# A change to a kernel

A Trainium2 kernel in Tile. Each change is traced through the code before it is run; then its result is given, and at the end why.

## The inputs

From the reference program:

~~~python
D_MODEL = 1024
BATCH = 1
SEQ = 2048
DEPTH = 2
GRID_W = 64
CTX_LEN = 256
N_GROUPS = 4
BRANCH_W = D_MODEL // N_GROUPS
D_MIX = N_GROUPS * BRANCH_W
HEAD_DIM = 64
EPS = 1e-6
ROPE_BASE = 10000.0
GLA_HEADS = BRANCH_W // HEAD_DIM
GLA_DV = HEAD_DIM
GLA_DK = HEAD_DIM // 2
GLA_RANK = 16
GLA_TAU = 16.0
GLA_CHUNK = 64
FNET_GROUPS = 4
FNET_GW = BRANCH_W // FNET_GROUPS
SWA_HEADS = BRANCH_W // HEAD_DIM
SWA_KV_HEADS = 2
SWA_GROUP = SWA_HEADS // SWA_KV_HEADS
SWA_WINDOW = 128
SWA_BLOCK = 128
NA_HEADS = BRANCH_W // HEAD_DIM
NA_KH_MAX = 8
NA_KW = 16
PROJ_WIDTH = (4 * GLA_HEADS * GLA_DK + 2 * GLA_RANK + 2 * BRANCH_W
              + 2 * BRANCH_W
              + 2 * BRANCH_W + 2 * SWA_KV_HEADS * HEAD_DIM
              + 4 * BRANCH_W)
kernel_name = "hybrid_parallel_group_flow_trunk"
_drawn_inputs = setup_inputs
def setup_inputs(seed: int = 0) -> dict:
    key = jax.random.key(seed)
    ks = jax.random.split(key, 20)
    def nrm(k, shape, s):
        return jax.random.normal(k, shape, jnp.float32) * s
    return {
        "x": nrm(ks[0], (BATCH, SEQ, D_MODEL), 1.0),
        "c": nrm(ks[1], (BATCH, D_MODEL), 1.0),
        "ctx": nrm(ks[2], (BATCH, CTX_LEN, D_MODEL), 1.0),
        "c_ctx": nrm(ks[3], (D_MODEL,), 1.0),
        "norm_w": 1.0 + nrm(ks[4], (DEPTH, D_MODEL), 0.02),
        "ada_w": nrm(ks[5], (DEPTH, D_MODEL, 3 * D_MODEL), 0.5 * D_MODEL ** -0.5),
        "ada_b": nrm(ks[6], (DEPTH, 3 * D_MODEL), 0.02),
        "w_in": nrm(ks[7], (DEPTH, D_MODEL, PROJ_WIDTH), D_MODEL ** -0.5),
        "w_out": nrm(ks[8], (DEPTH, D_MIX, D_MODEL), D_MIX ** -0.5),
        "gla_dec_w": nrm(ks[9], (DEPTH, 2, GLA_RANK, GLA_HEADS * GLA_DK), GLA_RANK ** -0.5),
        "gla_dec_b": nrm(ks[10], (DEPTH, 2, GLA_HEADS * GLA_DK), 0.5),
        "gla_out_norm": 1.0 + nrm(ks[11], (DEPTH, GLA_DV), 0.02),
        "fnet_w": nrm(ks[12], (DEPTH, BRANCH_W, BRANCH_W), BRANCH_W ** -0.5),
        "swa_q_norm": 1.0 + nrm(ks[13], (DEPTH, HEAD_DIM), 0.02),
        "swa_k_norm": 1.0 + nrm(ks[14], (DEPTH, HEAD_DIM), 0.02),
        "swa_sink": nrm(ks[15], (DEPTH, SWA_HEADS), 0.5),
        "na_q_norm": 1.0 + nrm(ks[16], (DEPTH, HEAD_DIM), 0.02),
        "na_k_norm": 1.0 + nrm(ks[17], (DEPTH, HEAD_DIM), 0.02),
        "na_rel_bias": nrm(ks[18], (DEPTH, NA_HEADS, 2 * NA_KH_MAX - 1, 2 * NA_KW - 1), 0.1),
    }
def setup_inputs(seed=0):
    import zlib
    import numpy as np
    out = dict(_drawn_inputs(seed))
    spreads = {}
    factors = {'ctx': 3.676,
     'norm_w': 8.0,
     'ada_b': 3.374,
     'gla_out_norm': 8.0,
     'swa_q_norm': 8.0,
     'swa_k_norm': 8.0,
     'swa_sink': 8.0,
     'na_q_norm': 8.0,
     'na_k_norm': 8.0,
     'na_rel_bias': 8.0}
    for name, (base, spread) in spreads.items():
        noise = np.random.default_rng([zlib.crc32(name.encode()), seed]).standard_normal(out[name].shape)
        drawn = base * np.exp(spread * noise) if base else spread * noise
        out[name] = __import__('jax').numpy.asarray(drawn.astype(out[name].dtype))
    for name, factor in factors.items():
        out[name] = (out[name] * factor).astype(out[name].dtype)
    return out
~~~

## The kernel

This version passes the check below. Parts that the changes do not touch are left out, as marked.

~~~python
from contextlib import ExitStack
import numpy as np
import concourse.bass as bass
import concourse.tile as tile
from concourse import mybir
F32 = mybir.dt.float32
F32R = mybir.dt.float32r
U8 = mybir.dt.uint8
I32 = mybir.dt.int32
AF = mybir.ActivationFunctionType
ALU = mybir.AluOpType
PSUM = bass.MemoryType.PSUM
AX = mybir.AxisListType
D = 1024
KB = 8
SUB = 256
NSUB = 9
# ... lines 18 to 21 left out
HPB = 3
# ... lines 23 to 29 left out
CG_COL = (0, 8, 24, 32)
CG_TYPE = (0, 1, 1, 2)
class Kern:
# ... lines 33 to 36 left out
        if self.dbg is not None and any(name.startswith(d) for d in self.dbg):
# ... lines 38 to 40 left out
    def build(self, upto=99):
        nc, tc, a = self.nc, self.tc, self.a
        with ExitStack() as ctx:
            self.const = ctx.enter_context(tc.tile_pool(name="const", bufs=1))
            self.hp = ctx.enter_context(tc.tile_pool(name="hp", bufs=HPB))
            self.wp = ctx.enter_context(tc.tile_pool(name="wp", bufs=2))
            self.xp = ctx.enter_context(tc.tile_pool(name="xp", bufs=2))
            self.ev = ctx.enter_context(tc.tile_pool(name="ev", bufs=2))
            self.sm = ctx.enter_context(tc.tile_pool(name="sm", bufs=4))
            self.pp = ctx.enter_context(tc.tile_pool(name="pp", bufs=2, space=PSUM))
            self.pS = ctx.enter_context(tc.tile_pool(name="pS", bufs=1, space=PSUM))
            self.pm = ctx.enter_context(tc.tile_pool(name="pm", bufs=2, space=PSUM))
            self.py = ctx.enter_context(tc.tile_pool(name="py", bufs=1, space=PSUM))
            self.ph = ctx.enter_context(tc.tile_pool(name="ph", bufs=1, space=PSUM))
            self.consts()
            self.trunk()
    def cload(self, name, shape, src, dt=F32):
# ... lines 58 to 60 left out
    def consts(self):
        nc, a = self.nc, self.a
        nc.scalar.preload_act_table_set("exp_and_others")
        self.idn = self.cload("idn", [128, 128], a["idn"])
        self.ucum = self.cload("ucum", [128, 2, 128], a["ucum"])
        self.lmask = self.const.tile([128, 8, 128], U8, name="lmask")
        lm = self.xp.tile([128, 8, 128], F32, tag="xa", name="lm")
# ... lines 68 to 76 left out
    def layer_consts(self, L):
        nc, a = self.nc, self.a
        def bc(name, n, bufs=1):
            t = self.const.tile([128, n], F32, name=f"{name}_{L}", tag=name, bufs=bufs)
            nc.sync.dma_start(t, a[name][L].rearrange("(o d) -> o d", o=1).to_broadcast([128, n]))
            return t
        self.wcq, self.wck = bc("wcq", 256), bc("wck", 128)
        self.wdq, self.wdk = bc("wdq", 256), bc("wdk", 256)
        for w in (self.wcq, self.wdq):
            nc.vector.tensor_scalar(out=w, in0=w, scalar1=0.125, scalar2=None, op0=ALU.mult)
        self.won = bc("won", 256)
        ns = self.nsink[L] = bc("sink", 4, 2)
# ... lines 89 to 95 stand in the diff
        csb = pool.tile([128, 2, D], F32, name="csb", tag="csb", bufs=1)
        for i, nm in enumerate(("c", "c_ctx")):
            nc.sync.dma_start(csb[:, i], a[nm].rearrange("(o d) -> o d", o=1).to_broadcast([128, D]))
        nc.scalar.activation(out=csb, in_=csb, func=AF.Silu)
        for part in parts:
            lo, n = (0, 16) if part == 0 else (16, 8)
            acc = self.const.tile([128, n, 2], F32, name=f"ada{L}", tag=f"ada{part}", bufs=2)
            ab = self.const.tile([128, n], F32, name=f"adab{L}", tag=f"adab{part}", bufs=2)
            nc.sync.dma_start(ab, a["ada_b"][L][:, lo:lo + n])
            for b in range(n):
                for c in range(2):
# ... lines 107 to 109 left out
                    for s in range(2):
                        j = pool.tile([128, 512], F32, tag="adaj", name="adaj", bufs=1)
                        nc.vector.tensor_tensor_reduce(out=j, in0=w, in1=csb[:, s, cc], scale=1.0,
                                                       scalar=acc[:, b, s:s + 1] if c else 0.0,
                                                       op0=ALU.mult, op1=ALU.add, accum_out=acc[:, b, s:s + 1])
            nc.vector.tensor_tensor(out=acc, in0=acc, in1=ab.rearrange("p (b o) -> p b o", o=1).to_broadcast([128, n, 2]), op=ALU.add)
            if part == 0:
                nw = self.const.tile([128, 8], F32, name=f"nw{L}", tag="nw", bufs=2)
                nc.sync.dma_start(nw, a["norm_w"][L])
                am = self.const.tile([128, 8, 2], F32, name=f"am{L}", tag="am", bufs=2)
                nc.vector.scalar_tensor_tensor(out=am, in0=acc[:, 8:16], scalar=1.0,
                                               in1=nw.rearrange("p (b o) -> p b o", o=1).to_broadcast([128, 8, 2]),
# ... lines 122 to 127 stand in the diff
        ms = self.sm.tile([128, n], F32, tag=f"ms{n}{tag}", name="ms")
        nc.vector.tensor_scalar(out=ms, in0=ss, scalar1=scale, scalar2=EPS, op0=ALU.mult, op1=ALU.add)
# ... lines 130 to 145 stand in the diff
        return hi, lo
    def mm3(self, out, ah, al, bh, bl):
        nc = self.nc
        for k in range(KB):
# ... lines 150 to 156 stand in the diff
        st = 1 if s == 0 else 0
        for t in range(2):
            c = slice(t * 128, t * 128 + 128)
            x = self.xp.tile([128, KB, 128], F32, tag="xa", name="x")
            nc.sync.dma_start(x, self.xsrc[L][s][:, :, c])
            sq = self.xp.tile([128, KB, 128], F32, tag="xb", name="sq", bufs=1)
            nc.scalar.activation(out=sq, in_=x, func=AF.Square)
            nc.gpsimd.tensor_tensor(out=sq[:, 0:4], in0=sq[:, 0:4], in1=sq[:, 4:8], op=ALU.add)
            p1 = self.ph.tile([128, 512], F32, tag="h", name="p1")
            for k in range(4):
                nc.tensor.matmul(p1[:, 0:1], sq[:, k], self.ocol, start=(k == 0), stop=(k == 3))
            rs = self.rstd(p1[:, 0:1], 1, 1.0)
            rb = self.sm.tile([128, 128], F32, tag="rb", name="rb", bufs=2)
            nc.vector.tensor_copy(out=rb, in_=rs.to_broadcast([128, 128]))
            nc.tensor.matmul(p1[:, 128:256], rb, self.idn, start=True, stop=True)
            nc.vector.tensor_tensor(out=x, in0=x, in1=p1[:, 128:256].rearrange("p (o c) -> p o c", o=1).to_broadcast([128, KB, 128]), op=ALU.mult)
            for k in range(KB):
                nc.vector.tensor_scalar(out=x[:, k], in0=x[:, k], scalar1=self.mod[L, "am"][:, k, st:st + 1],
# ... lines 175 to 180 stand in the diff
        hh, hl = h
        wh, wl = w
        if name in ("aqk", "ag", "bg", "cg", "dg"):
            ps = self.pp.tile([128, 2, SUB], F32, tag="p", name="ps")
            for b in range(2):
                c = slice(b * 128, b * 128 + 128)
                self.mm3(ps[:, b], lambda k: wh[:, k, c], lambda k: wl[:, k, c], lambda k: hh[:, k], lambda k: hl[:, k])
            e = self.ev.tile([128, 2, SUB], F32, tag="e", name="ev")
            if name == "aqk":
                nc.scalar.activation(out=e[:, 1], in_=ps[:, 0], func=AF.Copy, scale=32.0 ** -0.5)
# ... lines 191 to 205 stand in the diff
            c = slice(t * 128, t * 128 + 128)
            self.mm3(ps[:, t], lambda k: hh[:, k, c], lambda k: hl[:, k, c], lambda k: wh[:, k], lambda k: wl[:, k])
        e = self.ev.tile([128, 2, SUB], F32, tag="e", name="ev")
        if name in ("av", "bv"):
            nc.scalar.copy(e, ps)
            nc.sync.dma_start((self.sav if name == "av" else self.sbv)[s], e)
        elif name == "dv":
            nc.scalar.copy(e, ps)
# ... lines 214 to 223 left out
    def split_t(self, e, n, dst, s, grid=False):
# ... lines 225 to 229 left out
        hi = self.ev.tile([128, 2, 256], F32R, tag="sq", name="th")
        lo = self.ev.tile([128, 2, 256], F32R, tag="e", name="tl")
# ... lines 232 to 278 left out
    def gla_fast(self, L, s, head, pool):
        nc = self.nc
        full = not (s == 0 and L == 1)
        kq, av, sa = head
# ... lines 283 to 294 left out
        A = pool.tile([128, 2, SUB], F32, tag="A", name="A", bufs=2)
        B = pool.tile([128, 2, SUB], F32, tag="B", name="B", bufs=2)
# ... lines 297 to 302 left out
        for t in range(2):
            T = 2 * s + t
            c = slice(t * 128, t * 128 + 128)
            rec = pool.tile([128, 2, 256], F32, tag="rec", name="rec", bufs=3)
            pk = self.pm.tile([128, 512], F32, tag="m", name="pk")
            for d in range(2):
                nc.tensor.transpose(pk[:, d * 128:d * 128 + 128], A[:, d, c], self.idn)
            ktt = pool.tile([128, 2, 128], F32, tag="ktt", name="ktt", bufs=2)
            nc.scalar.copy(ktt, pk[:, 0:256].rearrange("p (d c) -> p d c", d=2))
            pu = self.pm.tile([128, 2, 256], F32, tag="m", name="pu")
            for d in range(2):
                nc.tensor.matmul(pu[:, d], ktt[:, d], av[:, t], start=True, stop=True)
            uf = pool.tile([128, 256], F32, tag="uf", name="uf", bufs=2)
            for d, o in ((0, uf), (1, rec[:, 1])):
# ... lines 317 to 329 stand in the diff
                    sfe = pool.tile([128, 256], F32, tag="sfe", name="sfe", bufs=2)
                    nc.vector.tensor_scalar(out=sfe, in0=self.sf, scalar1=ee[:, t, 0:1], scalar2=None, op0=ALU.mult)
                    nc.tensor.matmul(po[:, 0:256], B[:, 0, c], sfe, start=True, stop=True)
                for h in range(4):
                    hc = slice(h * 64, h * 64 + 64)
                    nc.tensor.matmul(po[:, hc], P[:, h], av[:, t, hc], start=(self.sf is None), stop=True, skip_group_check=True)
                nc.scalar.copy(rec[:, 0], po[:, 0:256])
            sf = self.const.tile([128, 256], F32, tag="sf", name="sf", bufs=2)
# ... lines 338 to 347 left out
            nc.sync.dma_start(self.so[T][:, 640:642], ee[:, 2 + t])
    def gla_heads(self, subs, pool, bufs=2):
        nc = self.nc
        sa = pool.tile([128, len(subs), 2, 256], F32, tag="sa", name="sa", bufs=1)
        sr = pool.tile([128, len(subs), 2, 256], F32, tag="sr", name="sr", bufs=1)
        out = []
        for i, s in enumerate(subs):
            kq = pool.tile([128, 2, SUB], F32, tag="kq", name="kq", bufs=bufs)
# ... lines 356 to 364 stand in the diff
            nc.scalar.activation(out=sa[:, i], in_=pz, func=AF.Abs)
            nc.vector.tensor_scalar(out=sr[:, i], in0=pz, scalar1=-1.0, scalar2=0.0, op0=ALU.mult, op1=ALU.max)
            out.append((kq, av, sa[:, i]))
        nc.scalar.activation(out=sa, in_=sa, func=AF.Exp, scale=-1.0)
        nc.scalar.activation(out=sa, in_=sa, func=AF.Ln, bias=1.0)
        nc.gpsimd.tensor_tensor(out=sa, in0=sa, in1=sr, op=ALU.add)
        return out
    def gla_slow(self, L, s, pool):
        nc = self.nc
        full = not (s == 0 and L == 1)
        kq, av, sa = self.gla_heads([s], pool, 1)[0]
# ... lines 376 to 401 left out
        for t in range(2):
            c = slice(t * 128, t * 128 + 128)
            rec = pool.tile([128, 2, 256], F32, tag="rec", name="rec", bufs=2)
# ... lines 405 to 418 left out
        for t in range(2):
            T = 2 * s + t
            rec, uf = recs[t]
            if full:
                P = self.gla_scores(ab, kq, t, pool)
# ... lines 424 to 443 left out
    def gla_levels(self, kq, cum, pool):
        nc = self.nc
        ab = pool.tile([128, 8, 2, SUB], F32, tag="ab", name="ab", bufs=1)
        for i, b in enumerate(LEVELS):
            cf = cum[:, 0].rearrange("p (n f b) -> p n f b", f=2, b=b)
            cb = cum[:, 1].rearrange("p (n f b) -> p n f b", f=2, b=b)
# ... lines 450 to 453 left out
            xa = x[:, 0].rearrange("p (n f b) -> p n f b", f=2, b=b)
# ... lines 455 to 468 left out
    def gla_scores(self, ab, kq, t, pool):
        nc = self.nc
        c = slice(t * 128, t * 128 + 128)
        P = pool.tile([128, 4, 128], F32, tag="P", name="P", bufs=1)
        for g in range(2):
            for h in range(4):
                r = slice(32 * h, 32 * h + 32)
                ps = self.pm.tile([128, 4, 128], F32, tag="m", name="psl")
# ... lines 477 to 490 left out
    def gla_guard(self, L):
# ... lines 492 to 502 left out
        with tc.If(ok < 1):
            with tc.tile_pool(name=f"gs{L}", bufs=1) as pool:
                self.sf = None
                for s in range(NSUB):
                    self.gla_slow(L, s, pool)
    def gla_bwd(self, L, pool):
        nc = self.nc
# ... lines 510 to 516 stand in the diff
                nc.sync.dma_start(rec[:, 256:512], self.so[T][:, 256:512])
                nc.sync.dma_start(rec[:, 640:642], self.so[T][:, 640:642])
            if full:
# ... lines 520 to 526 stand in the diff
                sq = pool.tile([128, 256], F32, tag="bsq", name="bsq", bufs=2)
                nc.scalar.activation(out=sq, in_=o, func=AF.Square)
                ss = self.sm.tile([128, 4], F32, tag="gss", name="gss")
                nc.vector.tensor_reduce(out=ss, in_=sq.rearrange("p (h d) -> p h d", d=64), op=ALU.add, axis=AX.X)
                rs = self.rstd(ss, 4, 1.0 / 64, "g")
                nc.gpsimd.tensor_tensor(out=o, in0=o, in1=self.won, op=ALU.mult)
                nc.vector.tensor_tensor(out=sq.rearrange("p (h d) -> p h d", d=64), in0=o.rearrange("p (h d) -> p h d", d=64),
                                        in1=rs.rearrange("p (h o) -> p h o", o=1).to_broadcast([128, 4, 64]), op=ALU.mult)
# ... lines 535 to 541 stand in the diff
            if sb is None:
                nc.vector.tensor_copy(out=s2, in_=rec[:, 256:512])
            else:
                nc.vector.scalar_tensor_tensor(out=s2, in0=sb, scalar=rec[:, 641:642], in1=rec[:, 256:512], op0=ALU.mult, op1=ALU.add)
            sb = s2
    def fnet(self, L, pool, ctx):
        nc, a = self.nc, self.a
        nk = 2 if ctx else 9
        wf = pool.tile([128, 2, 256], F32, tag="wf", name="wf", bufs=1)
        nc.sync.dma_start(wf, a["fnet_w"][L])
        cs64 = pool.tile([128, 2, 128], F32, tag="cs64", name="cs64", bufs=1)
# ... lines 553 to 559 stand in the diff
        XT = pool.tile([128, 2, 2, 9, 128], F32, tag="XT", name="XT", bufs=1)
        for cb in range(2):
            cc = slice(cb * 128, cb * 128 + 128)
            if ctx:
                v = pool.tile([128, 16, 128], F32, tag="v", name="v", bufs=1)
                nc.sync.dma_start(v[:, 0:2], self.sbv[0][:, :, cc])
                w = pool.tile([128, 16, 128], F32, tag="sd", name="sd", bufs=1)
                nc.vector.tensor_tensor(out=w[:, 0], in0=v[:, 0], in1=v[:, 1], op=ALU.add)
                nc.vector.tensor_tensor(out=w[:, 1], in0=v[:, 0], in1=v[:, 1], op=ALU.subtract)
# ... lines 569 to 599 stand in the diff
                if not ctx and lo < 8:
                    m0 = max(lo, 1)
                    nc.vector.tensor_tensor(out=yv[:, 16 - m0:16 - hi:-1, ::-1], in0=pa[0][:, m0 - lo:], in1=bs[:, m0 - lo:], op=ALU.subtract)
            if ctx:
                nc.sync.dma_start(self.y[L][1][0][:, ob], yT[:, 0:256])
            else:
                for s in range(1, 9):
                    nc.sync.dma_start(self.y[L][1][s][:, ob], yT[:, (s - 1) * 256:s * 256])
    def fft16(self, pool, cc):
# ... lines 609 to 613 left out
        sd = pool.tile([128, 16, 128], F32, tag="sd", name="sd", bufs=1)
# ... lines 615 to 671 left out
    def load_q(self, pool, src, n):
# ... lines 673 to 682 left out
        for q, st, ss in parts:
            for x in ss:
                for o in range(2):
                    self.nc.sync.dma_start(x[64 * o:64 * o + 64], src(d))
                d += 1
            self.nc.scalar.copy(q, st)
# ... lines 689 to 695 stand in the diff
    def attend(self, pool, qa, qb, h, kloc, nloc, kc, bias, nsink=None, split=False):
        nc = self.nc
        n, a0 = nloc + 256, 512 - nloc
        p = self.pS.tile([128, 1024], F32, tag="s", name="pse")
        for lo, hi, k in ((a0, 512, kloc), (512, 768, kc)):
            if hi > lo:
                nc.tensor.matmul(p[:, lo:hi], qa[:, h], k, start=True, stop=False)
                nc.tensor.matmul(p[:, lo:hi], qb[:, h], k, start=False, stop=True)
        S = pool.tile([128, 772], F32, tag="S", name="S", bufs=3)
        m = self.sm.tile([128, 4], F32, tag="am", name="am", bufs=6)
        so, pi = S[:, 0:n], p[:, a0:768]
        if split:
            so, pi = (x.rearrange("p (a b) -> p a b", a=2) for x in (so, pi))
        nc.vector.tensor_tensor_reduce(out=so, in0=pi, in1=bias, scale=-1.0, scalar=3e38 if nsink is None else nsink,
                                       op0=ALU.add, op1=ALU.min, accum_out=m[:, 0:1])
        w = n
        if nsink is not None:
            nc.gpsimd.tensor_copy(out=S[:, n:n + 1], in_=nsink)
# ... lines 714 to 728 stand in the diff
    def pipeline(self, items, lead=2, early=5):
        n = len(items)
        res = [None] * n
        for i in range(-early, n + lead):
            if i + early < n and items[i + early][0] is not None:
                items[i + early][0]()
            if 0 <= i < n:
                res[i] = items[i][1]()
            if i >= lead:
                items[i - lead][2](res[i - lead])
    def kv_tiles(self, pool, kt, vt, h0, t0, n):
# ... lines 740 to 742 left out
        if n:
            kst = pool.tile([128, 2, 1024], F32R, tag="kst", name="kst", bufs=2)
            self.load_k(pool, kst, kt, h0, t0, n)
        vc = pool.tile([128, 2, 2, 128], F32R, tag="vc", name="vc", bufs=1)
        for c in range(2):
            self.load_v(pool, vc[:, c], vt[c * 128:c * 128 + 128, h0 * 64:h0 * 64 + 128])
        return kc, vc, kst
    def head_out(self, pool, st, i, S, vs, out):
        nc = self.nc
        if i == 0:
# ... lines 753 to 759 stand in the diff
        nc.scalar.copy(half, py[64:128])
        nc.vector.tensor_tensor(out=half, in0=py[0:64], in1=half, op=ALU.add)
        hv = half.rearrange("p a (r c) -> p a r c", c=out.shape[-1])
        nc.gpsimd.tensor_tensor(out=out, in0=hv[:, 0], in1=hv[:, 1], op=ALU.add)
    def swa(self, L, pool, jobs):
# ... lines 765 to 767 left out
        lat = [j for j in jobs if j >= 0]
# ... lines 769 to 773 left out
        def front(j, h):
# ... lines 775 to 784 left out
            vs = [vc[:, c, g] for c in range(2)]
# ... lines 786 to 788 left out
            k0, k1 = (b0 - base) * 128, (b1 - base + 1) * 128
# ... lines 790 to 792 left out
            S = self.attend(pool, qa, qb, h, kst[:, g, k0:k1], k1 - k0, kc[:, g], bias, ns, j == 15)
# ... lines 794 to 803 left out
    def na(self, L, pool, rg):
# ... lines 805 to 812 left out
        def front(hp, cg, i):
            c0 = CG_COL[cg]
            kc, vc, kst = st[hp]
            if i == 0:
                st["q"] = self.load_q(pool, lambda d: grid[d].rearrange("(h d) a b c -> d h a b c", d=64)[:, 2 * hp:2 * hp + 2, rg, cg], 2)
                vs = []
                for n in range(ng):
                    vd = pool.tile([128, 2, 128], F32R, tag="vd", name="vd", bufs=10)
                    src = svd[256 + (r0 + 4 * n) * 64:256 + (r0 + 4 * n + 4) * 64].rearrange("(r c) d -> r c d", c=64)
# ... lines 822 to 830 left out
            kv = kst[:, i].rearrange("p (r c) -> p r c", c=64)[:, 0:r1 - r0, c0:c0 + 32]
            S = self.attend(pool, qa, qb, i, kv, nloc, kc[:, i], st["b", i][:, a0:768])
# ... lines 833 to 843 left out
    def na_ctx_rows(self, L, pool):
# ... lines 845 to 849 left out
        def front(hp, t, i):
            if i == 0:
                st["q"] = self.load_q(pool, lambda d: sqd[d].rearrange("(h d) t -> d h t", d=64)[:, 2 * hp:2 * hp + 2, t * 128:t * 128 + 128], 2)
            kc, vc, _ = st[hp]
# ... lines 854 to 863 left out
    def prep_mix(self, L, s):
        nc = self.nc
        hh = self.hp.tile([128, KB, SUB], F32R, tag="hh", name="mh")
        hl = self.hp.tile([128, KB, SUB], F32R, tag="hl", name="ml")
        for t in range(2):
            c = slice(t * 128, t * 128 + 128)
            g = self.xp.tile([128, KB, 128], F32, tag="xa", name="g")
            y = self.xp.tile([128, KB, 128], F32, tag="xb", name="y", bufs=1)
# ... lines 872 to 878 stand in the diff
        return hh, hl
    def out_proj(self, L, subs):
        nc, a = self.nc, self.a
        with self.tc.high_priority():
            mix = {s: self.prep_mix(L, s) for s in subs}
        for j in range(4):
            with self.tc.high_priority():
                wh, wl = self.load_w(a["w_out"][L, j])
            for s in subs:
                st = 1 if s == 0 else 0
                hh, hl = mix[s]
                ps = self.pp.tile([128, 2, SUB], F32, tag="p", name="pso")
                for b in range(2):
                    c = slice(b * 128, b * 128 + 128)
                    self.mm3(ps[:, b], lambda k: wh[:, k, c], lambda k: wl[:, k, c], lambda k: hh[:, k], lambda k: hl[:, k])
                x = self.ev.tile([128, 2, SUB], F32, tag="sq", name="xo")
                nc.sync.dma_start(x, self.xsrc[L][s][:, 2 * j:2 * j + 2])
                for b in range(2):
                    nc.vector.scalar_tensor_tensor(out=x[:, b], in0=ps[:, b], scalar=self.mod[L, "gm"][:, 2 * j + b, st:st + 1], in1=x[:, b], op0=ALU.mult, op1=ALU.add)
                nc.sync.dma_start(self.xdst[L][s][:, 2 * j:2 * j + 2], x)
    def scratch(self, L):
        a = self.a
        sc = lambda n, shp: [self.scr(f"{n}{L}_{i}", shp) for i in range(NSUB)]
        if L == 0:
            self.xsrc[L] = [a["xin"][s] for s in range(NSUB)]
            self.xdst[L] = sc("x", [128, KB, SUB])
# ... lines 905 to 912 stand in the diff
        self.svc, self.svd = self.scr(f"vc{L}", [NT * 128, 128]), self.scr(f"vd{L}", [NT * 128, 256])
        self.so = [self.scr(f"so{L}_{i}", [128, 644]) for i in range(NT)]
        self.sg[L] = [sc(f"g{m}", [128, 2, SUB]) for m in range(4)]
        self.y[L] = [sc(f"y{m}", [128, 2, SUB]) for m in range(4)]
        self.sf = None
# ... lines 918 to 937 stand in the diff
    def mix_a(self, L, subs, extra=None):
        with self.tc.tile_pool(name=f"ga{L}_{subs[0]}", bufs=2) as p:
            heads = self.gla_heads(subs, p, 3)
            for s, hd in zip(subs, heads):
                self.gla_fast(L, s, hd, p)
            if extra is not None:
                self.ada(*extra, p)
# ... lines 945 to 968 stand in the diff
            self.layer_consts(L)
            if L == 0:
                with tc.tile_pool(name="ada0", bufs=2) as p, tc.high_priority():
# ... lines 972 to 1001 stand in the diff
    A = {}
    xa = np.concatenate([np.asarray(i["ctx"])[0], np.asarray(i["x"])[0]], 0)
    A["xin"] = _ci(xa.reshape(NSUB, SUB, KB, 128).transpose(0, 3, 2, 1))
    A["c"] = _ci(np.asarray(i["c"])[0])
    A["c_ctx"] = _ci(np.asarray(i["c_ctx"]))
    A["norm_w"] = _ci(np.asarray(i["norm_w"]).reshape(2, KB, 128).transpose(0, 2, 1))
    A["ada_b"] = _ci(np.asarray(i["ada_b"]).reshape(2, 24, 128).transpose(0, 2, 1))
    A["ada_w"] = _ci(np.asarray(i["ada_w"]).transpose(0, 2, 1).reshape(2, 24, 128, D))
    w = np.asarray(i["w_in"])
    def blk(cols):
        return w[:, :, cols].reshape(2, KB, 128, -1).transpose(0, 2, 1, 3)
    A["w_lr"] = _ci(blk(np.arange(*LR)))
# ... lines 1014 to 1023 stand in the diff
    A["wck"] = _ci(np.tile(np.asarray(i["swa_k_norm"]), (1, 2)))
    A["wdq"] = _ci(np.tile(np.asarray(i["na_q_norm"]), (1, 4)))
    A["wdk"] = _ci(np.tile(np.asarray(i["na_k_norm"]), (1, 4)))
    A["sink"] = _ci(np.asarray(i["swa_sink"]))
    A["fnet_w"] = _ci(np.asarray(i["fnet_w"]).reshape(2, 2, 128, 256).transpose(0, 2, 1, 3))
    A["nbias"] = _nbias(np.asarray(i["na_rel_bias"]))
    A.update(_consts())
    return A
def _nbias(rb):
    out = np.full((2, 3, 3, 128, 4, 512), NEG, np.float32)
    for rt, rg in enumerate((0, 1, 3)):
        r0, r1 = RG_ROWS[rg]
        for ct, cg in enumerate((0, 1, 3)):
            c0 = CG_COL[cg]
# ... lines 1038 to 1044 left out
            dx = np.clip(kc - qc, -15, 15) + 15
            ok, dy, dx = np.broadcast_arrays(ok, dy, dx)
# ... lines 1047 to 1050 left out
def _consts():
    A = {}
# ... lines 1053 to 1078 left out
    k1 = np.arange(128)
    def dft(L, r, k2s):
        o = []
        for k2 in k2s:
# ... lines 1083 to 1108 left out
~~~

## The check

Each version is built for the chip and then run in the instruction-level simulator with its race detector on. The run must end, and the outputs must be finite and agree with the reference within bounds. A version can fail by a data race, a semaphore race, a deadlock, NaN or inf, wrong values, a read of memory that it has not written, or a refusal by the build. The simulator fills memory that was never written with NaN and refuses most reads of bytes that still belong to an earlier tile. Tile gives a tile its slot at its first write; tiles of one tag take their slots in the order in which the code first writes them, while other ready work may be reordered; a deadlock over slots is found when the kernel is built.

## Change 1, to the kernel above

~~~diff
--- before.py
+++ after.py
@@ -89,7 +89,7 @@
         nc.vector.tensor_scalar(out=ns, in0=ns, scalar1=-1.0, scalar2=None, op0=ALU.mult)
         self.flag = self.const.tile([128, 4], F32, name=f"flag{L}", tag="flag")
         nc.vector.memset(self.flag, 0.0)
-        self.decx = self.const.tile([33, 256], F32, name=f"decx{L}", tag="decx")
+        self.decx = self.const.tile([65, 256], F32, name=f"decx{L}", tag="decx")
         nc.sync.dma_start(self.decx, a["decx"][L])
     def ada(self, L, parts, pool):
         nc, a = self.nc, self.a
@@ -122,6 +122,7 @@
                                                op0=ALU.add, op1=ALU.mult)
                 self.mod[L, "am"], self.mod[L, "bm"] = am, acc[:, 0:8]
             else:
+                nc.vector.tensor_scalar(out=acc, in0=acc, scalar1=0.5, scalar2=None, op0=ALU.mult)
                 self.mod[L, "gm"] = acc
     def rstd(self, ss, n, scale, tag=""):
         nc = self.nc
@@ -130,16 +131,21 @@
         rs = self.sm.tile([128, n], F32, tag=f"rs{n}{tag}", name="rs")
         nc.gpsimd.tensor_tensor(out=rs, in0=ms, in1=self.mhalf.to_broadcast([128, n]), op=ALU.pow)
         return rs
-    def load_w(self, src, n=256, tag=""):
-        nc = self.nc
-        lo = self.wp.tile([128, KB, n], F32R, tag="wlo" + tag, name="wlo", bufs=1 if tag else 2)
-        hi = self.wp.tile([128, KB, n], F32R, tag="whi" + tag, name="whi", bufs=1 if tag else 2)
-        kb = KB if tag else 2
-        for i in range(0, KB, kb):
-            k = slice(i, i + kb)
+    def load_w_lr(self, src):
+        nc = self.nc
+        w = self.wp.tile([128, KB, 64], F32R, tag="wlr", name="wlr", bufs=1)
+        raw = self.wp.tile([128, 2, 256], F32, tag="wraw", name="wraw", bufs=3).rearrange("p a (b n) -> p (a b) n", n=32)[:, 0:KB]
+        nc.sync.dma_start(raw, src)
+        nc.scalar.copy(w[:, :, 0:32], raw)
+        nc.vector.tensor_tensor(out=w[:, :, 32:64], in0=raw, in1=w[:, :, 0:32], op=ALU.subtract)
+        return w, None
+    def load_w(self, src):
+        nc = self.nc
+        lo = self.wp.tile([128, KB, 256], F32R, tag="wlo", name="wlo", bufs=2)
+        hi = self.wp.tile([128, KB, 256], F32R, tag="whi", name="whi", bufs=2)
+        for i in range(0, KB, 2):
+            k = slice(i, i + 2)
             raw = self.wp.tile([128, 2, 256], F32, tag="wraw", name="wraw", bufs=3)
-            if tag:
-                raw = raw.rearrange("p a (b n) -> p (a b) n", n=n)[:, 0:KB]
             nc.sync.dma_start(raw, src[:, k])
             nc.scalar.copy(hi[:, k], raw)
             (nc.gpsimd if i % 4 else nc.vector).tensor_tensor(out=lo[:, k], in0=raw, in1=hi[:, k], op=ALU.subtract)
@@ -150,7 +156,7 @@
             nc.tensor.matmul(out, ah(k), bh(k), start=(k == 0), stop=False)
             nc.tensor.matmul(out, ah(k), bl(k), start=False, stop=False)
             nc.tensor.matmul(out, al(k), bh(k), start=False, stop=(k == KB - 1))
-    def prep_h(self, L, s):
+    def prep_h(self, L, s, save):
         nc = self.nc
         hh = self.hp.tile([128, KB, SUB], F32R, tag="hh", name="hh")
         hl = self.hp.tile([128, KB, SUB], F32R, tag="hl", name="hl")
@@ -175,6 +181,19 @@
                                         scalar2=self.mod[L, "bm"][:, k, st:st + 1], op0=ALU.mult, op1=ALU.add)
             nc.scalar.copy(hh[:, :, c], x)
             nc.gpsimd.tensor_tensor(out=hl[:, :, c], in0=x, in1=hh[:, :, c], op=ALU.subtract)
+            if save:
+                nc.sync.dma_start(self.sh[s][:, :, c], x)
+        return hh, hl
+    def reload_h(self, s):
+        nc = self.nc
+        hh = self.hp.tile([128, KB, SUB], F32R, tag="hh", name="hh2")
+        hl = self.hp.tile([128, KB, SUB], F32R, tag="hl", name="hl2")
+        for t in range(2):
+            c = slice(t * 128, t * 128 + 128)
+            x = self.xp.tile([128, KB, 128], F32, tag="xa", name="x2")
+            nc.sync.dma_start(x, self.sh[s][:, :, c])
+            nc.scalar.copy(hh[:, :, c], x)
+            nc.gpsimd.tensor_tensor(out=hl[:, :, c], in0=x, in1=hh[:, :, c], op=ALU.subtract)
         return hh, hl
     def project(self, L, name, s, h, w):
         nc = self.nc
@@ -191,15 +210,18 @@
                 nc.scalar.copy(e[:, 0], ps[:, 1])
                 nc.sync.dma_start(self.skq[s], e)
             else:
-                nc.scalar.copy(e, ps)
+                nc.scalar.activation(out=e, in_=ps, func=AF.Tanh, scale=0.5)
+                nc.vector.scalar_tensor_tensor(out=e, in0=e, scalar=1.0, in1=ps, op0=ALU.add, op1=ALU.mult)
                 nc.sync.dma_start(self.sg[L]["abcd".index(name[0])][s], e)
             return
         if name == "lr":
             ps = self.pp.tile([128, 512], F32, tag="p", name="plr")
-            self.mm3(ps[0:32, 0:SUB], lambda k: wh[:, k], lambda k: wl[:, k], lambda k: hh[:, k], lambda k: hl[:, k])
+            for k in range(KB):
+                nc.tensor.matmul(ps[0:64, 0:SUB], wh[:, k], hh[:, k], start=(k == 0), stop=False)
+                nc.tensor.matmul(ps[0:64, 0:SUB], wh[:, k], hl[:, k], start=False, stop=(k == KB - 1))
             e = self.ev.tile([128, 2, SUB], F32, tag="e", name="ev")
-            nc.scalar.copy(e[0:32, 0], ps[0:32, 0:SUB])
-            nc.sync.dma_start(self.slr[s], e[0:32, 0])
+            nc.scalar.copy(e[0:64, 0], ps[0:64, 0:SUB])
+            nc.sync.dma_start(self.slr[s], e[0:64, 0])
             return
         ps = self.pp.tile([128, 2, SUB], F32, tag="p", name="ps")
         for t in range(2):
@@ -317,13 +339,13 @@
                 nc.vector.scalar_tensor_tensor(out=o, in0=pu[:, d], scalar=ee[:, 2 * d + t, 0:1], in1=self.bmask, op0=ALU.mult, op1=ALU.mult)
             if full:
                 P = pool.tile([128, 4, 128], F32, tag="P", name="P", bufs=2)
-                for h in range(4):
-                    r = slice(32 * h, 32 * h + 32)
-                    ps = self.pm.tile([128, 2, 128], F32, tag="m", name="psl", padded_shape=[128, 4, 128])
-                    for d in range(2):
-                        nc.tensor.matmul(ps[:, d], A[r, d, c], B[r, d, c], start=True, stop=True, tile_position=(32 * h, 0))
-                    nc.scalar.copy(P[:, h], ps[:, 0])
-                    nc.vector.copy_predicated(P[:, h], self.lmask[:, 7], ps[:, 1])
+                ps = self.pS.tile([128, 2, 4, 128], F32, tag="s", name="psl")
+                for d in range(2):
+                    for h in range(4):
+                        r = slice(32 * h, 32 * h + 32)
+                        nc.tensor.matmul(ps[:, d, h], A[r, d, c], B[r, d, c], start=True, stop=True, tile_position=(32 * h, 0))
+                nc.scalar.copy(P, ps[:, 0])
+                nc.vector.copy_predicated(P, self.lmask[:, 7:8].to_broadcast([128, 4, 128]), ps[:, 1])
                 nc.gpsimd.tensor_tensor(out=P, in0=P, in1=self.dmul.rearrange("p (o c) -> p o c", o=1).to_broadcast([128, 4, 128]), op=ALU.mult)
                 po = self.py.tile([128, 512], F32, tag="y", name="po")
                 if self.sf is not None:
@@ -356,9 +378,9 @@
             nc.sync.dma_start(kq, self.skq[s])
             av = pool.tile([128, 2, 256], F32, tag="av", name="av", bufs=bufs)
             nc.sync.dma_start(av, self.sav[s])
-            lrt = pool.tile([33, 2, 128], F32, tag="lrt", name="lrt", bufs=bufs)
-            nc.vector.memset(lrt[32:33], 1.0)
-            nc.sync.dma_start(lrt[0:32].rearrange("p t c -> p (t c)"), self.slr[s])
+            lrt = pool.tile([65, 2, 128], F32, tag="lrt", name="lrt", bufs=bufs)
+            nc.vector.memset(lrt[64:65], 1.0)
+            nc.sync.dma_start(lrt[0:64].rearrange("p t c -> p (t c)"), self.slr[s])
             pz = self.pm.tile([128, 2, 256], F32, tag="m", name="pz")
             for t in range(2):
                 nc.tensor.matmul(pz[:, t], lrt[:, t], self.decx, start=True, stop=True)
@@ -510,7 +532,7 @@
         sb = None
         for T in [1, 0] + list(range(17, 1, -1)):
             full = not (T < 2 and L == 1)
-            rec = pool.tile([128, 644], F32, tag="brec", name="brec", bufs=4)
+            rec = pool.tile([128, 644], F32, tag="brec", name="brec", bufs=3)
             if full:
                 nc.sync.dma_start(rec[:, 0:642], self.so[T][:, 0:642])
             else:
@@ -520,7 +542,7 @@
                 o = rec[:, 0:256]
                 if sb is not None:
                     po = self.py.tile([128, 512], F32, tag="y", name="pob")
-                    sbe = pool.tile([128, 256], F32, tag="sbe", name="sbe", bufs=2)
+                    sbe = pool.tile([128, 256], F32, tag="sbe", name="sbe", bufs=1)
                     nc.vector.tensor_scalar(out=sbe, in0=sb, scalar1=rec[:, 640:641], scalar2=None, op0=ALU.mult)
                     nc.tensor.matmul(po[:, 0:256], rec[:, 512:640], sbe, start=True, stop=True)
                     nc.vector.tensor_tensor(out=o, in0=po[:, 0:256], in1=o, op=ALU.add)
@@ -535,7 +557,7 @@
                 pt = self.pm.tile([128, 512], F32, tag="m", name="pyt")
                 for b in range(2):
                     nc.tensor.transpose(pt[:, b * 128:b * 128 + 128], sq[:, b * 128:b * 128 + 128], self.idn)
-                y = pool.tile([128, 2, 128], F32, tag="by", name="by", bufs=2)
+                y = pool.tile([128, 2, 128], F32, tag="by", name="by", bufs=1)
                 nc.scalar.copy(y, pt[:, 0:256].rearrange("p (b c) -> p b c", b=2))
                 nc.sync.dma_start(self.y[L][0][T // 2][:, :, (T % 2) * 128:(T % 2) * 128 + 128], y)
             s2 = self.const.tile([128, 256], F32, tag="sbk", name="sbk", bufs=2)
@@ -553,7 +575,7 @@
         nc.sync.dma_start(cs64, a["cs64"])
         G = pool.tile([128, 2, 2, 256], F32, tag="G", name="G", bufs=1)
         for cb in range(2):
-            pg = self.pm.tile([128, 2, 256], F32, tag="m", name="pg")
+            pg = self.pS.tile([128, 4, 256], F32, tag="s", name="pg")[:, 0:2]
             for i in range(2):
                 nc.tensor.matmul(pg[:, i], cs64[:, i], wf[:, cb], start=True, stop=True)
             nc.scalar.copy(G[:, cb], pg)
@@ -569,31 +591,34 @@
                 yr, yn = {0: w[:, 0], 1: w[:, 1]}, {}
             else:
                 yr, yn = self.fft16(pool, cc)
-            for k2 in range(nk):
-                T = pool.tile([128, 384], F32, tag="T", name="T", bufs=3)
-                if ctx:
-                    nc.sync.dma_start(T[:, 0:256], a["tdftc"][k2])
-                else:
-                    nc.sync.dma_start(T, a["tdft"][k2])
-                px = self.pm.tile([128, 2, 128], F32, tag="m", name="px")
-                nc.tensor.matmul(px, yr[k2], T[:, 0:256], start=True, stop=(k2 not in yn))
-                if k2 in yn:
-                    nc.tensor.matmul(px, yn[k2], T[:, 128:384], start=False, stop=True)
-                nc.scalar.copy(XT[:, cb, :, k2], px)
+            for k0 in range(0, nk, 4):
+                k1 = min(k0 + 4, nk)
+                px = self.pS.tile([128, 4, 2, 128], F32, tag="s", name="px")
+                for k2 in range(k0, k1):
+                    T = pool.tile([128, 384], F32, tag="T", name="T", bufs=2)
+                    if ctx:
+                        nc.sync.dma_start(T[:, 0:256], a["tdftc"][k2])
+                    else:
+                        nc.sync.dma_start(T, a["tdft"][k2])
+                    nc.tensor.matmul(px[:, k2 - k0], yr[k2], T[:, 0:256], start=True, stop=(k2 not in yn))
+                    if k2 in yn:
+                        nc.tensor.matmul(px[:, k2 - k0], yn[k2], T[:, 128:384], start=False, stop=True)
+                for i in range(2):
+                    (nc.scalar.copy if i else nc.vector.tensor_copy)(out=XT[:, cb, i, k0:k1], in_=px[:, 0:k1 - k0, i])
         groups = [(0, 2)] if ctx else [(0, 4), (4, 8), (8, 9)]
         kk = 2 if ctx else 16
         for ob in range(2):
             oc = slice(ob * 128, ob * 128 + 128)
-            yT = pool.tile([128, 2048], F32, tag="yT", name="yT", bufs=1)
+            yT = pool.tile([128, 2048], F32, tag=("v", "sd")[ob], name="yT", bufs=1)
             yv = yT[:, 0:kk * 128].rearrange("p (a b) -> p b a", b=kk)
             for lo, hi in groups:
                 n = (hi - lo) * 128
                 pa = []
+                p = self.pS.tile([128, 2, 512], F32, tag="s", name="pab")
                 for i in range(2):
-                    p = self.pm.tile([128, 512], F32, tag="m", name="pab")
                     for cb in range(2):
-                        nc.tensor.matmul(p[:, 0:n], G[:, cb, i, oc], XT[:, cb, i, lo:hi].rearrange("p a b -> p (a b)"), start=(cb == 0), stop=(cb == 1))
-                    pa.append(p[:, 0:n].rearrange("p (a b) -> p a b", b=128))
+                        nc.tensor.matmul(p[:, i, 0:n], G[:, cb, i, oc], XT[:, cb, i, lo:hi].rearrange("p a b -> p (a b)"), start=(cb == 0), stop=(cb == 1))
+                    pa.append(p[:, i, 0:n].rearrange("p (a b) -> p a b", b=128))
                 bs = pool.tile([128, 4, 128], F32, tag="bs", name="bs", bufs=2)[:, 0:hi - lo]
                 nc.scalar.copy(bs, pa[1])
                 nc.vector.tensor_tensor(out=yv[:, lo:hi], in0=pa[0], in1=bs, op=ALU.add)
@@ -689,7 +714,7 @@
         return qa, qb
     def load_v(self, pool, dst, src):
         nc = self.nc
-        v = pool.tile([128, 2, 64], F32, tag="vr", name="vr", bufs=4)
+        v = pool.tile([128, 2, 64], F32, tag="vr", name="vr", bufs=3)
         nc.sync.dma_start(v.rearrange("p h d -> p (h d)"), src)
         nc.scalar.copy(dst[:, :, 0:64], v)
         nc.gpsimd.tensor_tensor(out=dst[:, :, 64:128], in0=v, in1=dst[:, :, 0:64], op=ALU.subtract)
@@ -714,15 +739,16 @@
             w = n + 1
         nc.scalar.activation(out=S[:, 0:w], in_=S[:, 0:w], func=AF.Exp, scale=-1.0, bias=m[:, 0:1], accum_out=m[:, 1:2])
         nc.vector.reciprocal(out=m[:, 2:3], in_=m[:, 1:2])
-        nc.vector.tensor_scalar(out=S[:, 0:n], in0=S[:, 0:n], scalar1=m[:, 2:3], scalar2=None, op0=ALU.mult)
-        return S
-    def pt_split(self, S, n, hi, lo):
+        dg = pool.tile([128, 128], F32, tag="dg", name="dg", bufs=2)
+        nc.gpsimd.tensor_tensor(out=dg, in0=self.idn, in1=m[:, 2:3].to_broadcast([128, 128]), op=ALU.mult)
+        return S, dg
+    def pt_split(self, S, dg, n, hi, lo):
         nc = self.nc
         c0 = 0
         for w in ((4, 2) if n == 6 else (3, 2) if n == 5 else (n,)):
             p = self.pm.tile([128, 4, 128], F32, tag="m", name="ppt")
             for i in range(w):
-                nc.tensor.transpose(p[:, i], S[:, (c0 + i) * 128:(c0 + i + 1) * 128], self.idn)
+                nc.tensor.matmul(p[:, i], S[:, (c0 + i) * 128:(c0 + i + 1) * 128], dg, start=True, stop=True)
             nc.scalar.copy(hi(c0, c0 + w), p[:, 0:w])
             nc.vector.tensor_tensor(out=lo(c0, c0 + w), in0=p[:, 0:w], in1=hi(c0, c0 + w), op=ALU.subtract)
             c0 += w
@@ -753,7 +779,7 @@
             st["py"] = self.py.tile([128, 2, 2, 128], F32, tag="y", name="py")
         py = st["py"][:, i]
         pt = pool.tile([128, 6, 2, 128], F32R, tag="pt", name="pt", bufs=2)
-        self.pt_split(S, len(vs), lambda a, b: pt[:, a:b, 0], lambda a, b: pt[:, a:b, 1])
+        self.pt_split(*S, len(vs), lambda a, b: pt[:, a:b, 0], lambda a, b: pt[:, a:b, 1])
         for c, v in enumerate(vs):
             nc.tensor.matmul(py, v, pt[:, c], start=(c == 0), stop=(c == len(vs) - 1))
         half = pool.tile([64, 2, 128], F32, tag="half", name="half", bufs=1)
@@ -872,7 +898,6 @@
             for m in range(4):
                 nc.sync.dma_start(g[:, 2 * m:2 * m + 2], self.sg[L][m][s][:, :, c])
                 nc.sync.dma_start(y[:, 2 * m:2 * m + 2], self.y[L][m][s][:, :, c])
-            nc.scalar.activation(out=g, in_=g, func=AF.Silu)
             nc.vector.tensor_tensor(out=y, in0=y, in1=g, op=ALU.mult)
             nc.scalar.copy(hh[:, :, c], y)
             nc.gpsimd.tensor_tensor(out=hl[:, :, c], in0=y, in1=hh[:, :, c], op=ALU.subtract)
@@ -905,8 +930,9 @@
         else:
             self.xsrc[L] = self.xdst[0]
             self.xdst[L] = [None] + [a["out"][s] for s in range(NSUB - 1)]
+        self.sh = sc("h", [128, KB, SUB])
         self.skq, self.sbv, self.sav = (sc(n, [128, 2, SUB]) for n in ("kq", "bv", "av"))
-        self.slr = sc("lr", [32, SUB])
+        self.slr = sc("lr", [64, SUB])
         self.sqc, self.skd = (self.scr(f"{n}{L}", [2, 256, NT * 128]) for n in ("qc", "kd"))
         self.skc, self.sqd = self.scr(f"kc{L}", [2, 128, NT * 128]), self.scr(f"qd{L}", [2, 256, SUB])
         self.sqd_grid = self.scr(f"qg{L}", [2, 256, 4, 4, 128])
@@ -918,20 +944,20 @@
     def chunk_w(self, L, nm):
         with self.tc.high_priority():
             if nm == "lr":
-                return self.load_w(self.a["w_lr"][L], 32, "lr")
+                return self.load_w_lr(self.a["w_lr"][L])
             return self.load_w(self.a["w_in"][L, CHUNKS.index(nm)])
-    def chunks(self, L, subs, names, h):
+    def chunks(self, L, subs, names, h, ws={}):
         for nm in names:
-            w = self.chunk_w(L, nm)
+            w = ws.get(nm) or self.chunk_w(L, nm)
             for s in subs:
                 if not (L == 1 and s == 0 and nm in ("cq", "dq", "bv", "ag", "bg", "cg", "dg")):
                     self.project(L, nm, s, h[s], w)
-    def first_chunks(self, L, subs, names):
+    def first_chunks(self, L, subs, names, save=True):
         h = {}
         w = {nm: self.chunk_w(L, nm) for nm in names}
         for s in subs:
             with self.tc.high_priority():
-                h[s] = self.prep_h(L, s)
+                h[s] = self.prep_h(L, s, save and not (L == 1 and s == 0))
             for nm in names:
                 self.project(L, nm, s, h[s], w[nm])
         return h
@@ -945,24 +971,24 @@
     def mix_b(self, L, ctx):
         with self.tc.tile_pool(name=f"fn{L}_{int(ctx)}", bufs=2) as p:
             self.fnet(L, p, ctx)
-    def attention(self, L, name, *phases):
-        with self.tc.tile_pool(name=f"at{L}_{name}", bufs=2) as p:
+    def attention(self, L, *phases):
+        with self.tc.tile_pool(name=f"at{L}", bufs=2) as p:
             items = []
             for ph in phases:
                 if ph is None:
                     items += self.na_ctx_rows(L, p)
                 elif isinstance(ph, int):
                     items += self.na(L, p, ph)
-                elif callable(ph):
-                    items.append((None, lambda: None, lambda r, ph=ph: ph()))
-                else:
+                elif isinstance(ph, tuple):
+                    run, nop = lambda *r, f=ph[1]: f(), lambda *r: None
+                    items.append((None, run, nop) if ph[0] == "before" else (None, nop, run))
+                elif ph:
                     items += self.swa(L, p, ph)
             self.pipeline(items)
     def trunk(self):
         tc = self.tc
         T1, T2, T3 = [0, 1, 2], [3, 4, 5], [6, 7, 8]
-        first, gates = ["lr", "av", "aqk"], ["ag", "bg", "cg", "dg"]
-        rest = ["ckv", "cq", "dk", "dv", "dq", "bv"]
+        first, kv, gates = ["lr", "av", "aqk"], ["bv", "ckv", "dk", "dv"], ["ag", "bg", "cg", "dg"]
         for L in range(2):
             lat = lambda subs: [s for s in subs if not (L == 1 and s == 0)]
             self.scratch(L)
@@ -972,30 +998,36 @@
                     self.ada(0, [0], p)
             h = self.first_chunks(L, T1, first)
             self.mix_a(L, T1, (0, [1]) if L == 0 else (1, [1]))
-            self.chunks(L, T1, rest + gates, h)
+            self.chunks(L, T1, kv, h)
             if L == 0:
                 self.mix_b(L, True)
             else:
                 self.out_proj(0, T2)
-                self.out_proj(0, T3)
             h = self.first_chunks(L, T2, first)
             self.mix_a(L, T2, (1, [0]) if L == 0 else None)
-            self.chunks(L, T2, rest + gates, h)
-            h = self.first_chunks(L, T3, ["bv"])
-            self.chunks(L, T3, first, h)
+            self.chunks(L, T2, kv + ["dq"], h)
+            h = self.first_chunks(L, T3, first, False)
             self.mix_a(L, T3)
-            self.mix_b(L, False)
-            self.chunks(L, T3, ["ckv", "cq", "dk", "dv", "dq"], h)
+            self.chunks(L, T3, kv, h)
+            ws = {nm: self.chunk_w(L, nm) for nm in ("cq", "dq")}
             self.gla_guard(L)
             with tc.tile_pool(name=f"gb{L}", bufs=2) as p:
                 self.gla_bwd(L, p)
-            self.chunks(L, T3, gates, h)
+                self.fnet(L, p, False)
+            self.chunks(L, T3, ["cq", "dq"] + gates, h, ws)
+            def again(subs, names):
+                with tc.high_priority():
+                    h = {s: self.reload_h(s) for s in subs}
+                self.chunks(L, subs, names, h)
+            out = lambda subs: ("after", lambda: self.out_proj(L, subs))
+            redo = lambda subs, names: ("before", lambda: again(subs, names))
             ctx = ([-2, -1], None) if L == 0 else ([], )
-            self.attention(L, 0, ctx[0] + [0, 1, 2, 3], *ctx[1:], 0, lambda: self.out_proj(L, lat(T1)),
-                           [4, 5, 6, 7, 8, 9], 1, 2, lambda: self.out_proj(L, T2) if L == 1 else None,
-                           [10, 11, 12, 13, 14, 15], 3)
-            if L == 1:
-                self.out_proj(L, T3)
+            ph = [3, 2, [10, 11, 12, 13, 14, 15], redo(lat(T1), ["cq", "dq"] + gates), 0, ctx[0] + [0, 1, 2, 3], *ctx[1:]]
+            if L == 0:
+                ph += [out(T3), redo(T2, ["cq"] + gates), 1, [4, 5, 6, 7, 8, 9], out(T1)]
+            else:
+                ph += [redo(T2, ["cq"] + gates), out(T3), 1, [4, 5], [6, 7], out(lat(T1)), [8, 9], out([3, 4]), out([5])]
+            self.attention(L, *ph)
 def _ci(a):
     return np.ascontiguousarray(a)
 def _arrays(i):
@@ -1014,10 +1046,11 @@
     A["w_in"] = _ci(np.stack([blk(np.arange(*COLS[n])) for n in CHUNKS], 1))
     A["w_out"] = _ci(np.asarray(i["w_out"]).reshape(2, KB, 128, 4, 256).transpose(0, 3, 2, 1, 4))
     dw, db = np.asarray(i["gla_dec_w"]), np.asarray(i["gla_dec_b"])
-    dx = np.zeros((2, 33, 256), np.float32)
+    dx = np.zeros((2, 65, 256), np.float32)
     for d in range(2):
-        dx[:, 16 * d:16 * d + 16, 128 * d:128 * d + 128] = dw[:, d]
-        dx[:, 32, 128 * d:128 * d + 128] = db[:, d]
+        for o in (16 * d, 32 + 16 * d):
+            dx[:, o:o + 16, 128 * d:128 * d + 128] = dw[:, d]
+        dx[:, 64, 128 * d:128 * d + 128] = db[:, d]
     A["decx"] = dx
     A["won"] = _ci(np.tile(np.asarray(i["gla_out_norm"]), (1, 4)))
     A["wcq"] = _ci(np.tile(np.asarray(i["swa_q_norm"]), (1, 4)))
~~~

### Trace

1. Hunks in order.
- `decx` grows to [65,256]; `ada` part 1 halves `acc`.
- `load_w_lr` is new: tag `wlr` [128,8,64], hi in columns 0:32, lo in 32:64.
- `prep_h` saves `x` to DRAM `sh`; `reload_h` reads it back (tags `hh`, `hl`, `xa`).
- Gates use Tanh plus a `scalar_tensor_tensor`; "lr" writes `ps[0:64]`.
- `gla_fast` scores move from four `pm` tiles to one `pS` tile [128,2,4,128].
- `lrt` grows to 65 partitions; `brec`, `sbe`, `by`, `T`, `vr` lose a buffer.
- `fnet`: `pg`, `px`, `pab` move to `pS`; `yT` takes tags `v`, `sd`.
- `attend` returns `dg`; `pt_split` uses a matmul with `dg`.
- Silu is removed from `prep_mix`; `slr` is [64,SUB].
- `chunks`, `attention`, `trunk` are reordered; host `dx` has 65 rows.

2. Low-rank path. `w[:, :, 0:32]` is written by `nc.scalar.copy`, and `w[:, :, 32:64]` by the subtract. The matmul gives rows 0:32 = hi·h and rows 32:64 = lo·h. The host fills `dx` at `o` = 0, 32 for d=0 and 16, 48 for d=1, with the bias in row 64. `memset(lrt[64:65], 1.0)` starts at partition 64. The pz matmul contracts 65 rows of both operands from partition 0, so hi and lo rows sum under the same weights. All 65 rows have a writer.

3. Gate algebra. `e = (tanh(x/2) + 1) * x` equals 2·silu(x). The output projection is linear in the mix, and `gm` is halved after `ab` is added, so the factor 2 cancels. The vector op has one PSUM input, `ps`, and one SBUF input, `e`, which the Trainium skill's page "PSUM — Partial Sum Buffer" permits.

4. GLA scores, shapes. `ps` is [128,2,4,128] fp32: 1024 floats, 4 KiB per partition, two banks. That matches the [128,1024] `pse` tile of tag `s`. The element offset of `ps[:, d, h]` is d·512 + h·128. For d=0 the offsets are 0, 128, 256, 384, all in the first bank. For d=1 they are 512, 640, 768, 896, all in the second bank.

5. GLA scores, the loop by hand. The line is `nc.tensor.matmul(ps[:, d, h], A[r, d, c], B[r, d, c], start=True, stop=True, tile_position=(32 * h, 0))`.
- d=0, h=0: rows 0:32, row tile 0, bank 0, columns 0:128.
- d=0, h=1: rows 32:64, row tile 32, bank 0, columns 128:256.
- d=0, h=2 and h=3: row tiles 64 and 96, bank 0.
- d=1, h=0..3: the same four row tiles, bank 1.
The stationary operand has 128 columns (`c`), so every write covers all four quadrants.

6. Are these four writes ordered? They are neighbours on TensorE. Both `nc.scalar.copy(P, ps[:, 0])` and `copy_predicated` now come after all eight matmuls, so no reader stands between them. Their output columns are disjoint and their inputs `A`, `B` are already complete, so no data dependency separates h=0 from h=1. The Trainium skill's page "TensorE: Matmul & The Clock Gate" states that matmuls in distinct row groups run concurrently, starting about 4 ns apart. Its program order fixes start and end order but does not stop them overlapping. The page "PSUM — Partial Sum Buffer" states that different row tiles must not access one bank at the same time, that software must synchronise them, and that such a pair raised the collision error when measured.

7. What the removed block provided. It allocated `ps = self.pm.tile(..., padded_shape=[128, 4, 128])` inside the `h` loop, so each row tile had its own full-bank tile. Both d matmuls in a tile shared one row tile. With `pm` at two buffers, h=2 reused the slot of h=0 only after its ScalarE and VectorE readers had finished. That allocation kept row tiles apart by bank or by wait, and it is gone. Four row tiles now write one bank with nothing between them, which is a bank conflict.

8. When it is first met. `full = not (s == 0 and L == 1)` is true for L=0, s=0. `mix_a(0, T1, ...)` calls `gla_fast` for s=0, t=0 directly after `first_chunks`. The conflict therefore arises in the first GLA tile and repeats for every full tile.

9. `start=True` clearing. Each score matmul is its own group, so clearing bits loses no data. In `px`, k2=0 and 1 share bank 0 at offsets 0 and 256, and the group of k2=0 closes before k2=1 starts. `pab` places i=0 and i=1 at offsets 0 and 512, in separate banks. For nk=9 the trips are k0 = 0, 4, 8, and the last copies `px[:, 0:1, i]`, which was just written.

10. `yT` on tags `v` and `sd`. It is 2048 floats, equal to [128,16,128]. It is first written after the `cb` loop, when `yr` and `yn` have been consumed into `XT`. The release of those slots depends on nothing `yT` produces. The body of `fft16` is mostly left out.

11. `dg`. The matmul gives out[k,q] = S[q,k]·rinv[q], which is the normalised transpose. GpSimd reads only SBUF. With lead=2, front(2) is traced before back(0), so the third `dg` needs a slot while bufs=2. Its write waits on the TensorE reads in back(0). Those reads need dg0, S0 and `pm`, none of which depend on dg2. Tile may reorder ready work, so no cycle is shown.

12. Scratch names. `sh[s]` is saved for T1 and T2, except s=0 at L=1. It is read by `redo(lat(T1))` and `redo(T2)`, the same sets, and T3 passes `save=False` and is never reloaded. At L=1, `xsrc` for T3 comes from `out(T3)` of layer 0, T1 from `out(T1)`, and T2 from `out_proj(0, T2)` ahead of `first_chunks(1, T2)`. The `dq` chunk for T2 and T3 precedes `na` 3 and 2, and for T1 it precedes `na` 0. The `cq` chunk for T1 precedes blocks 0..3, and for T2 blocks 4..9. The mapping of blocks and row groups to subs is partly left out. `out(T1)` at L=0 follows the last swa items.

13. Slots and space. `ws` holds both `whi`/`wlo` slots across `gla_guard`, and their readers come in `chunks` afterwards. `gla_bwd` and `fnet` now share one pool while several tags shrink. The SBUF total cannot be formed from the printed lines.

14. Weighing. The row-tile conflict of steps 5 to 8 follows from printed lines, holds on every schedule and sits at L=0, s=0. A build refusal for space or a slot deadlock would come earlier, but neither is demonstrated. The arithmetic changes close. The forecast is a PSUM bank conflict among the score matmuls into `psl`.

Verdict before the run: it fails with a data race (chance of passing: 10 in 100).

### Result

The version failed with a data race.

~~~text
PsumBankConflict: PSUM bank conflict (core 0): PE WRITE(psl_1012) and the earlier PE WRITE(psl_1012) both use PSUM bank 2, partitions 0-31, and nothing orders them: the earlier instruction is PE instruction #489 and engine PE is only synchronized with PE instructions through #479. PSUM collision: two Tensor Engine matmuls from different row tiles (stationary operands at SBUF partitions 0 and 32, tiling mode 32x128) write the same PSUM bank quadrant (partitions 0-127 and 0-127) without ordering. The PE array runs different row tiles of one tiling mode concurrently; on trn2 this is NRT error 1004 (PSUM_COLLISION) at 4 or more fp32 columns per matmul and silently wrong sums at 1-2 columns.
Prior Instruction I-1013 :  PE Matmult wait:S[DVE_49]>=195 out=[dt.float32@psl_1012_set:[[1024, 128], [1, 128]]] in=[dt.float32@B_988_set:[[512, 32], [1, 128]], dt.float32@A_987_set:[[512, 32], [1, 128]]] start_tensor_calc=True stop_tensor_calc=True tile_size=(32, 128) tile_position=(0, 0) 
Current Instruction I-1014 :  PE Matmult out=[dt.float32@psl_1012_set+128:[[1024, 128], [1, 128]]] in=[dt.float32@B_988_set+16384:[[512, 32], [1, 128]], dt.float32@A_987_set+16384:[[512, 32], [1, 128]]] start_tensor_calc=True stop_tensor_calc=True tile_size=(32, 128) tile_position=(32, 0) 
~~~

## Trying a fix

Steps 5 to 7 found it: I-1013 is `ps[:, 0, 0]` at tile_position (0, 0), and I-1014, at `psl_1012_set+128`, is `ps[:, 0, 1]` at (32, 0), both in bank 2. A repair must give each of two row tiles its own bank and put readers before reuse.

~~~diff
--- before.py
+++ after.py
@@ -340,11 +340,13 @@
             if full:
                 P = pool.tile([128, 4, 128], F32, tag="P", name="P", bufs=2)
-                ps = self.pS.tile([128, 2, 4, 128], F32, tag="s", name="psl")
-                for d in range(2):
-                    for h in range(4):
+                for pr in range(2):
+                    ps = self.pS.tile([128, 2, 4, 128], F32, tag="s", name="psl")
+                    for q in range(2):
+                        h = 2 * pr + q
                         r = slice(32 * h, 32 * h + 32)
-                        nc.tensor.matmul(ps[:, d, h], A[r, d, c], B[r, d, c], start=True, stop=True, tile_position=(32 * h, 0))
-                nc.scalar.copy(P, ps[:, 0])
-                nc.vector.copy_predicated(P, self.lmask[:, 7:8].to_broadcast([128, 4, 128]), ps[:, 1])
+                        for d in range(2):
+                            nc.tensor.matmul(ps[:, q, d], A[r, d, c], B[r, d, c], start=True, stop=True, tile_position=(32 * h, 0))
+                    nc.scalar.copy(P[:, 2 * pr:2 * pr + 2], ps[:, :, 0])
+                    nc.vector.copy_predicated(P[:, 2 * pr:2 * pr + 2], self.lmask[:, 7:8].to_broadcast([128, 2, 128]), ps[:, :, 1])
                 nc.gpsimd.tensor_tensor(out=P, in0=P, in1=self.dmul.rearrange("p (o c) -> p o c", o=1).to_broadcast([128, 4, 128]), op=ALU.mult)
                 po = self.py.tile([128, 512], F32, tag="y", name="po")
~~~

Head h=0 writes only the first bank and h=1 only the second. The next `psl` takes the single `s` slot after both readers, so h=2 and h=3 are ordered behind them. Each bank holds two written blocks of 128 columns, and only those are read. Tile sizes and PSUM totals are unchanged. The main remaining risk is a second fault in the reordered trunk or the attention slots, which the run never reached. Chance of passing: 69 in 100.

The patched version passed the check.

The run confirms that the `psl` conflict is gone and that no second fault shows in this check; the patched version was not run on a chip. The patch cures the fault. It gives up part of the merge: four heads no longer share one copy, and the second pair waits for the first pair's readers. "A repair must give each of two row tiles its own bank" is too strong: a wait between different row tiles' writes to one bank would also serve.

## Why change 1 failed

The deciding rule is in the message and in the Trainium skill's page "PSUM — Partial Sum Buffer": different row tiles must not access one bank at once, and software must synchronise them. Before the change, a bank-padded `pm` tile allocated for each `h` protected these matmuls.

The fault is expected on a chip too: the page reports error 1004 from 4 fp32 columns per matmul, and these write 128 (not run on a chip).

The trace in hindsight. The forecast was right. Step 6 decided it, on the offsets of step 4 and the trips of step 5.

The first run reached the simulator, so the build had found no space refusal and no slot deadlock, the doubts of steps 11 and 13. The patched version keeps `yT`, `dg` and the trunk order, so those doubts close for this check. Steps 10 and 12 rested partly on left-out lines (`fft16`, the block mapping). Step 11 rested on Tile reordering ready work. The message does not name L, s or t, so step 8's placement in the first GLA tile is only likely.

To carry over. When row-tiled matmuls of one tiling mode (different `tile_position` rows) are merged into one PSUM tile, compute the bank and quadrants of each output slice, and check that no two row tiles write the same bank quadrant or that a wait or an explicit drain separates them. Disjoint columns of one bank do not separate them.
